# A change to a kernel

A Trainium2 kernel in raw Bass. Each change is traced through the code before it is run; then its result is given, and at the end why.

## The inputs

From the reference program:

~~~python
D_MODEL = 1024
BATCH = 1
SEQ = 2048
DEPTH = 1
N_MIXERS = 4
BLOCK = 128
EPS = 1e-6
SB_HEADS = 16
SB_HEAD_DIM = D_MODEL // SB_HEADS
SB_WIDTH = SB_HEADS * SB_HEAD_DIM
GM_WIDTH = 2 * D_MODEL
GM_CHUNK = 128
GM_GROUPS = 16
CV_WIDTH = 2 * D_MODEL
CV_KERNEL = 31
FX_HEADS = 16
FX_HEAD_DIM = D_MODEL // FX_HEADS
FX_WIDTH = FX_HEADS * FX_HEAD_DIM
kernel_name = "hybrid_sb_gmlp_conv_fox_trunk"
_drawn_inputs = setup_inputs
def setup_inputs(seed: int = 0) -> dict:
    key = jax.random.key(seed)
    ks = iter(jax.random.split(key, 32))
    nA, nB, nC, nD = _layer_counts()
    f32 = jnp.float32
    def nrm(shape, scale):
        return jax.random.normal(next(ks), shape, f32) * scale
    def gain(n, width):
        return 1.0 + nrm((n, width), 0.02)
    d_in = D_MODEL ** -0.5
    return {
        "x": nrm((BATCH, SEQ, D_MODEL), 1.0),
        "a_norm": gain(nA, D_MODEL),
        "a_w_in": nrm((nA, D_MODEL, 4 * SB_WIDTH), d_in),
        "a_w_out": nrm((nA, SB_WIDTH, D_MODEL), SB_WIDTH ** -0.5),
        "b_norm": gain(nB, D_MODEL),
        "b_w_in": nrm((nB, D_MODEL, 3 * GM_WIDTH), d_in),
        "b_v_ln_g": gain(nB, GM_WIDTH),
        "b_v_ln_b": nrm((nB, GM_WIDTH), 0.02),
        "b_w_s": nrm((nB, GM_GROUPS, GM_CHUNK, GM_CHUNK), GM_CHUNK ** -0.5),
        "b_b_s": 1.0 + nrm((nB, GM_GROUPS, GM_CHUNK), 0.1),
        "b_w_out": nrm((nB, GM_WIDTH, D_MODEL), GM_WIDTH ** -0.5),
        "c_norm": gain(nC, D_MODEL),
        "c_w_in": nrm((nC, D_MODEL, 3 * CV_WIDTH), d_in),
        "c_conv_w": nrm((nC, CV_KERNEL, CV_WIDTH), CV_KERNEL ** -0.5),
        "c_conv_b": nrm((nC, CV_WIDTH), 0.02),
        "c_ln_g": gain(nC, CV_WIDTH),
        "c_ln_b": nrm((nC, CV_WIDTH), 0.02),
        "c_w_out": nrm((nC, CV_WIDTH, D_MODEL), CV_WIDTH ** -0.5),
        "d_norm": gain(nD, D_MODEL),
        "d_w_in": nrm((nD, D_MODEL, 4 * FX_WIDTH + FX_HEADS), d_in),
        "d_b_f": 3.0 + nrm((nD, FX_HEADS), 0.5),
        "d_w_out": nrm((nD, FX_WIDTH, D_MODEL), FX_WIDTH ** -0.5),
        "final_norm": 1.0 + nrm((D_MODEL,), 0.02),
    }
def setup_inputs(seed=0):
    import zlib
    import numpy as np
    out = dict(_drawn_inputs(seed))
    spreads = {}
    factors = {'a_norm': 4.658, 'final_norm': 2.825}
    for name, (base, spread) in spreads.items():
        noise = np.random.default_rng([zlib.crc32(name.encode()), seed]).standard_normal(out[name].shape)
        drawn = base * np.exp(spread * noise) if base else spread * noise
        out[name] = __import__('jax').numpy.asarray(drawn.astype(out[name].dtype))
    for name, factor in factors.items():
        out[name] = (out[name] * factor).astype(out[name].dtype)
    return out
~~~

## The kernel

This version passes the check below. Parts that the changes do not touch are left out, as marked.

~~~python
import concourse.bass as bass
from concourse import mybir
from contextlib import ExitStack
F32 = mybir.dt.float32
F32R = mybir.dt.float32r
BF16 = mybir.dt.bfloat16
ALU = mybir.AluOpType
ACT = mybir.ActivationFunctionType
P = 128
S = 2048
D = 1024
H = 16
DH = D // H
KT = D // P
NB = S // P
CH = 512
NC = S // CH
CB = CH // P
EPS = 1e-6
Z_SCALE = DH ** -0.5
HD = D // 2
HH = H // 2
GB = 2
GT = GB * P
SCRATCH = 1024
KB = 1024
AT_IDENT = SCRATCH + 128
AT_HT_HI = AT_IDENT + 512
AT_HT_LO = AT_HT_HI + 64 * KB
BASE = AT_HT_LO + 64 * KB
AT_W = [(BASE + 8 * KB * b, BASE + 8 * KB * b + 4 * KB) for b in range(2)]
AT_Y = BASE + 16 * KB
AT_X = BASE + 24 * KB
AT_U = BASE + 32 * KB
AT_RT = BASE + 56 * KB
AT_DV = BASE + 68 * KB
AT_OST = BASE + 80 * KB
AT_A = BASE + 84 * KB
AT_B = BASE + 86 * KB
AT_MASK = BASE + 88 * KB
AT_VT = BASE + 90 * KB
AT_SMALL = AT_VT + 512
AT_WV = [(BASE, BASE + 16 * KB), (BASE + 32 * KB, BASE + 48 * KB)]
AT_XT = [BASE + 64 * KB, BASE + 68 * KB, BASE + 72 * KB]
AT_XROW = [BASE + 76 * KB, BASE + 84 * KB]
AT_VST = AT_OST
AT_JUNK = BASE + 92 * KB
AT_VFIRST = AT_U + 16 * KB
AT_PAIR = BASE + 76 * KB
AT_WO_HI = AT_HT_HI
AT_WO_LO = AT_HT_LO
AT_SLOT = [(AT_HT_HI + 32 * KB, AT_HT_HI + 40 * KB, AT_HT_LO + 32 * KB),
           (AT_HT_HI + 48 * KB, AT_HT_HI + 56 * KB, AT_HT_LO + 48 * KB)]
AT_SLOT += [(BASE + at * KB, BASE + (at + 8) * KB, BASE + (at + 16) * KB) for at in (0, 24, 48)]
AT_XAGAIN = [AT_HT_LO + 40 * KB, AT_HT_LO + 44 * KB, BASE + 72 * KB, BASE + 76 * KB]
AT_NORM_ROW = AT_HT_LO + 56 * KB
AT_JUNK2 = AT_HT_LO + 60 * KB
AT_STAT2 = AT_HT_LO + 62 * KB
def place(nc, name, shape, dt, offset):
    return nc.alloc_sbuf_tensor_at(name, shape, dt, offset=offset)
def as_f32(ap):
    return ap.bitcast(F32)
QPM = 3 * KT
LAST_G = KT - 2
def column_tiles():
    tiles = []
    for i in range(KT):
        tiles += [("k", i), ("q", i)]
        if i >= 2:
            tiles.append(("g", i - 2))
    return tiles + [("g", i) for i in range(LAST_G, KT)]
def projection_groups():
    number = {tile: n for n, tile in enumerate(TILES)}
    order = []
    for i in range(KT):
        k, q = number["k", i], number["q", i]
        order += [(k, 0), (q, 0), (k, 1)] if i == 0 else [(k, 0), (k, 1), (q, 0)]
        order += [(k, 2), (k, 3), (q, 1), (q, 2), (q, 3)]
        if i >= 2:
            order += [(number["g", i - 2], c) for c in range(NC)]
    first, last = number["g", LAST_G], number["g", KT - 1]
    return order + [(first, 0), (first, 1), (last, 0), (last, 1), (first, 2), (last, 2), (first, 3), (last, 3)]
TILES = column_tiles()
GROUPS = projection_groups()
NT = len(TILES)
NG = len(GROUPS)
GROUP_OF = {(TILES[t][0], TILES[t][1], c): g for g, (t, c) in enumerate(GROUPS)}
FIRST_G = [min(g for g, (t, _) in enumerate(GROUPS) if t == n) for n in range(NT)]
FINAL_G = [max(g for g, (t, _) in enumerate(GROUPS) if t == n) for n in range(NT)]
def stores_through(g):
    return sum(16 if TILES[t][0] == "g" else 32 for t, _ in GROUPS[:g + 1])
GATES_STORED = stores_through(NG - 1)
def column_tile_index(tile):
    kind, pair = tile
    return {"q": 0, "k": KT, "g": 2 * KT}[kind] + pair
STEPS = [(h, c, j, r) for h in range(H) for c in range(NC) for j in range(c, NC) for r in range(CB)]
HS = len(STEPS) // H
NS = len(STEPS)
LEAD_SCORES = 9
LEAD_TURN = 2
LEAD_SCAN = 6
RU, RZ, RT, RO, RP = 3, 2, 3, 2, 2
TURN_AFTER = 4
BEFORE = 4
LEAD_FILL = 6
FILL_NUM, FILL_DEN = 697, 200
def filled(n):
    made = BEFORE * QPM + LEAD_FILL * min(n + 1 + LEAD_SCORES, LEAD_SCORES)
    return min(made + max(n + 1, 0) * FILL_NUM // FILL_DEN, NG * QPM)
def done_step(g):
    n = -LEAD_SCORES - 1
    while filled(n) < (g + 1) * QPM:
        n += 1
    return n
DONE = [done_step(g) for g in range(NG)]
LOAD_W = {DONE[FINAL_G[t - 2]] + 1: t for t in range(2, NT)}
HI_W = {n + 5: t for n, t in LOAD_W.items()}
LO_W = {n + 7: t for n, t in LOAD_W.items()}
GROUPS_DONE = {n: [g for g in range(BEFORE, NG) if DONE[g] == n] for n in range(-LEAD_SCORES, NS + 8)}
WO_FROM = DONE[GROUP_OF["g", KT - 1, 1]] + 1
def each_head(offsets):
    return {max(HS * h + at, -LEAD_SCORES): (h, j) for h in range(H) for j, at in enumerate(offsets) if h or j > 1}
PAIR_LOAD = each_head((-17, -14, -10, -3))
PAIR_DIF = each_head((-14, -11, -7, 0))
PAIR_HI = each_head((-12, -9, -5, 2))
PAIR_LO = each_head((-10, -7, -3, 4))
TG = S // GT
OUTM = GB * 2 * QPM
RG = len(AT_SLOT)
RX = len(AT_XAGAIN)
SHORT_FROM = DONE[GROUP_OF["g", KT - 1, 2]] + 1
REST_FROM = max(DONE[NG - 1] + 1, NS - HS + 4 * CB + 3)
PIECE = 2
PIECES = KT // PIECE
PIECE_STEP = [SHORT_FROM + 5, SHORT_FROM + 7, SHORT_FROM + 9, REST_FROM + 2] + [REST_FROM + 5 + 2 * i for i in range(PIECES)]
SUM_AT = {n: i for i, n in enumerate(PIECE_STEP)}
GATE_AT = {n + 2: i for i, n in enumerate(PIECE_STEP)}
LOW_AT = {n + 4: i for i, n in enumerate(PIECE_STEP)}
OUT_FROM = REST_FROM + 5
OUT_FILL = 6
def out_filled(n):
    return min(max(n + 1 - OUT_FROM, 0) * OUT_FILL, OUTM)
def score_cols(m):
    _, c, j, r = STEPS[m]
    return r * P if j == c else 0
def sigma_block(m):
    _, c, j, r = STEPS[m]
    return CB - 1 - r if j == c else r
def turn_width(m):
    _, c, j, _ = STEPS[m]
    return (sigma_block(m) + 1) * P if j == c else CH
def chunk_end(m):
    h, c, j, r = STEPS[m]
    return NC * h + c if j == NC - 1 and r == CB - 1 else None
def inside(m):
    return 0 <= m < NS
CHAIN = 5
def rms_chain(nc, dve, chain, count, mean_sq, root, recip, tmp):
    def link(ins):
        nonlocal count
        ins.then_inc(chain, 1)
        count = count + 1
        dve.wait_ge(chain, count)
    link(nc.vector.reciprocal(recip, root))
    link(nc.vector.tensor_tensor(tmp, recip, recip, ALU.mult))
    link(nc.vector.tensor_tensor(tmp, tmp, mean_sq, ALU.mult))
    link(nc.vector.tensor_scalar(tmp, tmp, -0.5, 1.5, ALU.mult, ALU.add))
    link(nc.vector.tensor_tensor(recip, recip, tmp, ALU.mult))
    return count
def all_stages(nc, x, xT, a_norm, w_v, w_qkg, w_out, v_dram, qk_hi, qk_lo, g_dram, o_hi, o_lo,
                         final_norm, out):
    with ExitStack() as ctx:
        def sem(name):
            return ctx.enter_context(nc.semaphore(name))
        def sems(name, count):
            return [sem(f"{name}{n}") for n in range(count)]
        ident = place(nc, "ident", [P, P], F32, AT_IDENT)
# ... lines 178 to 204 left out
        rt_lo = [place(nc, f"r_turned_lo{n}", [P, CH], F32R, AT_RT + 4 * KB * n + 2 * KB) for n in range(RT)]
        o_st = [place(nc, f"o_stage{n}", [P, CH], F32, AT_OST + 2 * KB * n) for n in range(RO)]
        unbroken = place(nc, "unbroken", [P, CH], F32, AT_MASK)
        vT = place(nc, "v_first_T", [P, KT, NB], F32, AT_VT)
        wo_hi = place(nc, "wo_hi", [P, KT, D], F32R, AT_WO_HI)
        wo_lo = place(nc, "wo_lo", [P, KT, D], F32R, AT_WO_LO)
        wo_raw = place(nc, "w_out_raw", [P, KT, D], F32, AT_WO_LO)
        oa = [place(nc, f"o_part_hi{n}", [P, KT, GT], F32, at[0]) for n, at in enumerate(AT_SLOT)]
        ob = [place(nc, f"o_part_lo{n}", [P, KT, GT], F32, at[1]) for n, at in enumerate(AT_SLOT)]
        gt = [place(nc, f"gate{n}", [P, KT, GT], F32, at[2]) for n, at in enumerate(AT_SLOT)]
        m_hi = [place(nc, f"gated_hi{n}", [P, KT, GT], F32R, at[1]) for n, at in enumerate(AT_SLOT)]
        m_lo = [place(nc, f"gated_lo{n}", [P, KT, GT], F32R, at[2]) for n, at in enumerate(AT_SLOT)]
        xy = [place(nc, f"x_again{n}", [P, D], F32, at) for n, at in enumerate(AT_XAGAIN)]
# ... lines 218 to 221 left out
        def pb(name):
            return ctx.enter_context(nc.psum_tensor(name, [P, CH], F32))
# ... lines 224 to 262 left out
        s_plo = sem("made_lo_ready")
# ... lines 264 to 269 left out
        s_t = sem("turned")
        s_hi = sem("r_hi_ready")
        s_lo = sem("r_lo_ready")
        s_dvused = sem("dv_chunk_used")
        s_o = sem("o_ready")
        s_ost = sem("o_evacuated")
        s_woraw = sems("w_out_raw_loaded", KT)
        s_wohi = sem("w_out_hi_ready")
        s_wolo = sem("w_out_lo_ready")
        s_oout = sems("o_stored", RO)
        s_gst = sem("made_stored")
        s_in = sems("group_loaded", RG)
        s_first = sem("first_group_last_k_loaded")
        s_psum = sem("piece_summed")
        s_pstart = sem("piece_started")
        s_pgated = sem("piece_gated")
# ... lines 286 to 304 left out
        def block_of(s):
            return s // CB, slice((s % CB) * P, (s % CB + 1) * P)
        def piece_ks(i):
            k = i % PIECES * PIECE
            return slice(k, k + PIECE)
        def y_banks(n):
            return y_ps[max(n - 1, 0) % len(y_ps)]
        def quarter(q):
            return slice(2 * q, 2 * q + 2)
        def v_stored(eng, v):
            eng.wait_ge(s_vout[v % 2], sum(32 if n % NB else 16 for n in range(v % 2, v + 1, 2)))
        def dv_free(eng, h, j):
            if h and j < NC - 1:
                eng.wait_ge(s_dvused, (NC - 1) * (h - 1) + j + 1)
            if h and j == NC - 1:
                eng.wait_ge(s_o, NC * h)
        with nc.Block() as block:
            @block.sync
            def _(sp):
                def load_x(s):
                    if s >= 2:
                        sp.wait_ge(s_sumsq, s - 1)
                    sp.dma_start(xrow[s % 2][:], x[s * P:(s + 1) * P, :]).then_inc(s_x[s % 2], 16)
                def load_xT(n):
                    if n >= 3:
                        sp.wait_ge(s_hlo, n - 2)
                    sp.dma_start(xt[n % 3][:], xT[n % NB]).then_inc(s_xT[n % 3], 16)
                def load_wv(f, q):
                    sp.dma_start(wv_raw[f][:, quarter(q), :], w_v[f, :, quarter(q), :]).then_inc(s_wvraw[f][q], 16)
                def load_pair(h, j):
                    d = NC * h + j
                    if d >= 2:
                        sp.wait_ge(s_dlo, d - 1)
                    blocks = slice(j * CB, (j + 1) * CB)
                    sp.dma_start(va[d % 2][:], v_dram[h, 0:P, blocks, :]).then_inc(s_va[d % 2], 16)
                    sp.dma_start(vb[d % 2][:], v_dram[h, 1:P + 1, blocks, :]).then_inc(s_va[d % 2], 16)
                def load_w(t):
                    if t >= 2:
                        sp.wait_ge(s_p, FINAL_G[t - 2] + 1)
                    sp.dma_start(w_raw[t % 2][:], w_qkg[column_tile_index(TILES[t])]).then_inc(s_wraw[t % 2], 16)
                def load_k(h, j):
                    sp.wait_ge(s_gst, stores_through(GROUP_OF["k", h // 2, j]))
                    if h:
                        sp.wait_ge(s_z, STEPS.index((h - 1, j, j, CB - 1)) + 1)
                    rows, cols = slice(D + h * DH, D + (h + 1) * DH), slice(j * CH, (j + 1) * CH)
                    sp.dma_start(as_f32(k_parts[0:DH, cols]), qk_hi[rows, cols]).then_inc(s_k[j], 16)
                    sp.dma_start(as_f32(k_parts[DH:P, cols]), qk_lo[rows, cols]).then_inc(s_k[j], 16)
                def load_q(h, c):
                    sp.wait_ge(s_gst, stores_through(GROUP_OF["q", h // 2, c]))
                    before = (h, c - 2) if c >= 2 else (h - 1, c + 2)
                    if before[0] >= 0:
                        sp.wait_ge(s_z, STEPS.index((*before, NC - 1, CB - 1)) + 1)
                    rows, cols = slice(h * DH, (h + 1) * DH), slice(c * CH, (c + 1) * CH)
                    for tile, top, bottom in ((q_parts, qk_hi, qk_lo), (q_swapped, qk_lo, qk_hi)):
                        sp.dma_start(as_f32(tile[c % 2][0:DH, :]), top[rows, cols]).then_inc(s_q[c % 2], 16)
                        sp.dma_start(as_f32(tile[c % 2][DH:P, :]), bottom[rows, cols]).then_inc(s_q[c % 2], 16)
                def chunk_stored(c):
                    sp.wait_ge(s_oout[c % RO], 32 * ((NC * (H - 1) + c) // RO + 1))
                def load_group(t, k, loaded):
                    rows, cols = slice(k.start * P, k.stop * P), slice(t * GT, (t + 1) * GT)
                    for tile, src in ((oa, o_hi), (ob, o_lo), (gt, g_dram)):
                        sp.dma_start(tile[t % RG][:, k, :], src[rows, cols].rearrange("(k p) t -> p k t", p=P)).then_inc(loaded, 16)
                def load_xy(b):
                    if b >= RX:
                        sp.wait_ge(s_stored[b % RX], 16 * (b // RX))
                    sp.dma_start(xy[b % RX][:], x[b * P:(b + 1) * P, :]).then_inc(s_xy[b % RX], 16)
                sp.dma_start(norm_col[:], a_norm).then_inc(s_norm, 16)
                load_wv(0, 0)
                load_xT(0)
                sp.wait_ge(s_wvraw[0][0], 16)
                load_xT(1)
                load_wv(0, 1)
                load_wv(0, 2)
                load_x(0)
# ... lines 379 to 387 left out
                sp.wait_ge(s_zero, 1)
                sp.dma_start(v_dram[:, P, NB - 1, :], zeros[:]).then_inc(s_zrow, 16)
                for s in range(NB):
                    load_xT(NB + s)
                    if s == 3:
                        sp.wait_ge(s_v, NB)
                        load_w(0)
                        load_w(1)
                sp.wait_ge(s_v, 2 * NB)
                for v in range(2 * NB - 2, 2 * NB):
                    v_stored(sp, v)
                sp.wait_ge(s_zrow, 16)
                sp.dma_start(v_first[:].rearrange("t (h n) -> t h n", h=H),
                             v_dram[:, 0, :, :].rearrange("h t n -> t h n")).then_inc(s_vfirst, 16)
                load_pair(0, 0)
                load_pair(0, 1)
# ... lines 404 to 407 left out
                for n in range(-LEAD_SCORES, NS):
# ... lines 409 to 427 left out
                            load_k(h, 3)
                            load_q(h, 1)
                        if at == 12:
                            load_q(h, 2)
                        if at == 19:
                            load_q(h, 3)
                    if WO_FROM <= n < WO_FROM + KT:
                        k = n - WO_FROM
                        if k == 0:
                            sp.wait_ge(s_p, GROUP_OF["g", KT - 1, 1] + 1)
                        sp.dma_start(wo_raw[:, k, :], w_out[k * P:(k + 1) * P, :]).then_inc(s_woraw[k], 16)
                    if n == SHORT_FROM:
                        sp.wait_ge(s_p, GROUP_OF["g", KT - 1, 2] + 1)
                        sp.wait_ge(s_gst, stores_through(GROUP_OF["g", KT - 1, 0]))
                        for par in range(2):
                            sp.wait_ge(s_oout[par], 32 * (H - 2) * NC // 2)
                        load_group(0, slice(0, KT - 1), s_in[0])
                    if n == SHORT_FROM + 2:
                        for b in range(2):
                            load_xy(b)
                    if n == REST_FROM:
                        chunk_stored(0)
                        load_group(0, slice(KT - 1, KT), s_first)
                        sp.wait_ge(s_p, NG)
                        load_group(1, slice(0, KT), s_in[1])
                        sp.dma_start(norm_row[:], final_norm.rearrange("(a n) -> a n", a=1).to_broadcast([P, D])).then_inc(s_nrow, 16)
                    if n == NS - LEAD_SCORES:
                        sp.wait_ge(s_z, NS)
                        sp.wait_ge(s_gst, GATES_STORED)
                        chunk_stored(1)
                        load_group(2, slice(0, KT), s_in[2])
                    if n == NS - 1:
                        sp.wait_ge(s_t, NS)
                        load_group(3, slice(0, KT), s_in[3])
                sp.wait_ge(s_o, H * NC)
                load_xy(2)
                load_xy(3)
# ... lines 465 to 478 left out
            def _(pool):
                nc.gpsimd.memset(ident[:], 0.0).then_inc(s_ident, 1)
                pool.wait_ge(s_ident, 1)
                nc.gpsimd.affine_select(out=ident[:], in_=ident[:], compare_op=ALU.not_equal, fill=1.0, base=0,
                                        pattern=[[-1, P]], channel_multiplier=1).then_inc(s_ident, 1)
                nc.gpsimd.memset(unbroken[:], 1.0).then_inc(s_const, 1)
                pool.wait_ge(s_const, 1)
                nc.gpsimd.affine_select(out=unbroken[:], in_=unbroken[:], compare_op=ALU.is_ge, fill=0.0, base=0,
                                        pattern=[[-1, CH]], channel_multiplier=1).then_inc(s_const, 1)
                pool.wait_ge(s_norm, 16)
                for t in range(NT):
                    pool.wait_ge(s_wraw[t % 2], 16 * (t // 2 + 1))
                    for k in range(KT):
                        last = nc.gpsimd.tensor_scalar(w_raw[t % 2][:, k, :], w_raw[t % 2][:, k, :], norm_col[:, k:k + 1], None, ALU.mult)
                    last.then_inc(s_wnormed, 1)
                for k in range(KT):
                    pool.wait_ge(s_wohi, k + 1)
                    nc.gpsimd.tensor_tensor(wo_lo[:, k, :], wo_raw[:, k, :], as_f32(wo_hi[:, k, :]), ALU.subtract).then_inc(s_wolo, 1)
                for t in range(2, TG):
                    pool.wait_ge(s_in[t % RG], 48 * (t // RG + 1))
                    nc.gpsimd.tensor_tensor(oa[t % RG][:], oa[t % RG][:], ob[t % RG][:], ALU.add).then_inc(s_sum, 1)
                    pool.wait_ge(s_sum, t - 1)
                    blocks = oa[t % RG][:].rearrange("p k (b t) -> p k b t", t=P)
                    start_v = vT[:, :, t * GB:(t + 1) * GB].unsqueeze(3).to_broadcast([P, KT, GB, P])
                    nc.gpsimd.tensor_tensor(blocks, blocks, start_v, ALU.add).then_inc(s_start, 1)
            @block.tensor
            def _(pe):
                def turn_scale(s):
                    c, tok = block_of(s)
                    pe.wait_ge(s_chain, CHAIN * (s + 1))
                    nc.tensor.transpose(row_ps[c][:, tok], scale[:, s:s + 1].to_broadcast([P, P]), ident[:]).then_inc(s_row, 1)
                def products(v, ks):
# ... lines 511 to 577 left out
                def weigh(m):
                    h, c, j, r = STEPS[m]
                    w = turn_width(m)
                    if c == 0 and r == 0:
                        pe.wait_ge(s_dlo, NC * h + j + 1)
                    begin, end = j == c and r == 0, j == NC - 1 and r == CB - 1
                    if begin and NC * h + c:
                        pe.wait_ge(s_ost, NC * h + c)
                    pe.wait_ge(s_lo, m + 1)
                    weights = dv_head[:, j * CB + sigma_block(m), :]
                    nc.tensor.matmul(o_ps[:, 0:w], weights, rt_hi[m % RT][:, 0:w], start=begin, stop=False)
                    last = nc.tensor.matmul(o_ps[:, 0:w], weights, rt_lo[m % RT][:, 0:w], start=False, stop=end)
                    if end:
                        last.then_inc(s_o, 1)
                    elif j == c and r == CB - 1:
                        last.then_inc(s_dvused, 1)
                def put_out(start, stop):
                    for i in range(start, stop):
                        t, half, m = i // OUTM, i // QPM, i % QPM
                        n, f, k = half // 2, half % 2, m // 3
                        if i == 0:
                            pe.wait_ge(s_wolo, KT)
                            pe.wait_ge(s_plo, NG)
                        if half == 0 and m % (3 * PIECE) == 0:
                            pe.wait_ge(s_plow, k // PIECE + 1)
                        if i == OUTM:
                            pe.wait_ge(s_plow, 2 * PIECES)
                        if t >= 2 and i % OUTM == 0:
                            pe.wait_ge(s_mlo, t - 1)
                        if m == 0 and n == 1:
                            pe.wait_ge(s_res, f + 1)
                        if m == 0 and n >= len(y_ps) + 1:
                            pe.wait_ge(s_res, 2 * (n - len(y_ps)) + f + 1)
                        a, b = ((m_hi, wo_hi), (m_hi, wo_lo), (m_lo, wo_hi))[m % 3]
                        tok = slice(n % GB * P, (n % GB + 1) * P)
# ... lines 613 to 636 left out
            def _(act):
                def square(s):
                    act.wait_ge(s_x[s % 2], 16 * (s // 2 + 1))
                    if s:
                        act.wait_ge(s_sumsq, s)
                    nc.scalar.activation(junk[:], xrow[s % 2][:], ACT.Square, accum_out=stat[:, s, 0:1]).then_inc(s_sumsq, 1)
                def root(s):
                    act.wait_ge(s_mean, s + 1)
                    nc.scalar.activation(stat[:, s, 2:3], stat[:, s, 1:2], ACT.Sqrt).then_inc(s_root, 1)
                def h_hi(n):
                    c, tok = block_of(n % NB)
                    if n < NB:
                        act.wait_ge(s_xT[n % 3], 16 * (n // 3 + 1))
                    else:
                        act.wait_ge(s_scaled, n - NB + 1)
                        act.wait_ge(s_v, n + 1)
                    nc.scalar.activation(hT_hi[:, c, :, tok], xt[n % 3][:], ACT.Copy).then_inc(s_hhi, 1)
                def wv_high(f, q):
                    act.wait_ge(s_wvraw[f][q], 16)
                    for k in range(2 * q, 2 * q + 2):
                        last = nc.scalar.activation(wv_hi[f][:, k, :], wv_raw[f][:, k, :], ACT.Copy, scale=norm_col[:, k:k + 1])
                    last.then_inc(s_wvhi, 1)
# ... lines 659 to 671 left out
                def dv_hi(h, j):
                    d = NC * h + j
                    act.wait_ge(s_dif, d + 1)
                    dv_free(act, h, j)
                    nc.scalar.activation(dv_head[:, j * CB:(j + 1) * CB, 0:DH], va[d % 2][:], ACT.Copy).then_inc(s_dhi, 1)
                def weight_hi(t):
                    act.wait_ge(s_wnormed, t + 1)
                    nc.scalar.activation(w_hi[t % 2][:], w_raw[t % 2][:], ACT.Copy).then_inc(s_whi, 1)
                def made_high(g):
                    kind = TILES[GROUPS[g][0]][0]
                    act.wait_ge(s_p, g + 1)
                    if g:
                        act.wait_ge(s_gst, stores_through(g - 1))
                    if kind == "g":
                        nc.scalar.activation(as_f32(made_hi[:]), p_ps[g % RP][:], ACT.Sigmoid).then_inc(s_phi, 1)
                    else:
                        nc.scalar.activation(made_hi[:], p_ps[g % RP][:], ACT.Copy).then_inc(s_phi, 1)
                def store_made(g):
                    t, c = GROUPS[g]
                    kind, pair = TILES[t]
                    cols = slice(c * CH, (c + 1) * CH)
                    row = pair * P + (D if kind == "k" else 0)
                    act.wait_ge(s_plo, g + 1)
                    if kind == "g":
                        act.dma_start(g_dram[row:row + P, cols], as_f32(made_lo[:])).then_inc(s_gst, 16)
                    else:
                        act.dma_start(qk_hi[row:row + P, cols], as_f32(made_hi[:])).then_inc(s_gst, 16)
                        act.dma_start(qk_lo[row:row + P, cols], as_f32(made_lo[:])).then_inc(s_gst, 16)
                def stick(m):
                    w = CH - score_cols(m)
                    act.wait_ge(s_z, m + 1)
                    nc.scalar.activation(u_t[(m // CB) % RU][STEPS[m][3]][:, 0:w], z_ps[m % RZ][:, 0:w],
                                         ACT.Sigmoid, scale=-Z_SCALE).then_inc(s_u, 1)
                def hi(m):
                    w = turn_width(m)
                    act.wait_ge(s_t, m + 1)
                    nc.scalar.activation(rt_hi[m % RT][:, 0:w], t_ps[m % RT][:, 0:w], ACT.Copy).then_inc(s_hi, 1)
                def empty(e):
                    act.wait_ge(s_o, e + 1)
                    if e >= RO:
                        act.wait_ge(s_oout[e % RO], 32 * (e // RO))
                    nc.scalar.activation(o_st[e % RO][:], o_ps[:], ACT.Copy).then_inc(s_ost, 1)
                def store_o(e):
                    h, c = e // NC, e % NC
                    rows, cols = slice(h * DH, (h + 1) * DH), slice(c * CH, (c + 1) * CH)
                    act.wait_ge(s_ost, e + 1)
                    act.dma_start(o_hi[rows, cols], o_st[e % RO][0:DH, :]).then_inc(s_oout[e % RO], 16)
                    act.dma_start(o_lo[rows, cols], o_st[e % RO][DH:P, :]).then_inc(s_oout[e % RO], 16)
                def piece_start(i):
                    t, k = i // PIECES, piece_ks(i)
                    act.wait_ge(s_psum, i + 1)
                    for j in range(k.start, k.stop):
                        for b in range(GB):
                            part = oa[t][:, j, b * P:(b + 1) * P]
                            first = t * GB + b
                            last = nc.scalar.activation(part, part, ACT.Identity, bias=vT[:, j, first:first + 1])
                    last.then_inc(s_pstart, 1)
                def piece_high(i):
                    t, k = i // PIECES, piece_ks(i)
                    act.wait_ge(s_pgated, i + 1)
                    nc.scalar.activation(m_hi[t][:, k, :], oa[t][:, k, :], ACT.Copy).then_inc(s_phigh, 1)
                def gated_high(t):
                    act.wait_ge(s_gated, t - 1)
                    nc.scalar.activation(m_hi[t % RG][:], oa[t % RG][:], ACT.Copy).then_inc(s_mhi, 1)
                def y_root(n):
                    act.wait_ge(s_ymean, n + 1)
                    nc.scalar.activation(stat2[:, n % RX, 2:3], stat2[:, n % RX, 1:2], ACT.Sqrt).then_inc(s_yroot, 1)
# ... lines 739 to 780 left out
                empty_v(NB - 1)
                for s in range(NB):
                    empty_v(NB + s)
                    h_hi(NB + s)
                    if s in (7, 9):
                        weight_hi((s - 7) // 2)
                made_high(0)
                store_made(0)
                made_high(1)
                store_made(1)
                dv_hi(0, 0)
                dv_hi(0, 1)
                for g in range(2, BEFORE):
                    made_high(g)
                    store_made(g)
                act.wait_ge(s_vturned, 1)
                nc.scalar.activation(vT[:].rearrange("p k b -> p (k b)"), t_ps[2][:, 0:KT * NB], ACT.Copy).then_inc(s_vT, 1)
                for v in range(2 * NB - 2, 2 * NB):
                    v_stored(act, v)
                for n in range(-LEAD_SCORES, NS + 2):
                    ended = chunk_end(n - 1) if inside(n - 1) else None
                    if ended is not None:
                        empty(ended)
                    if inside(n + LEAD_SCORES):
                        stick(n + LEAD_SCORES)
                    if ended is not None:
                        store_o(ended)
                    if inside(n + LEAD_TURN):
                        hi(n + LEAD_TURN)
                    for g in GROUPS_DONE.get(n - 3, []):
                        store_made(g)
                    for g in GROUPS_DONE[n]:
                        made_high(g)
                    if n in HI_W:
                        weight_hi(HI_W[n])
                    if n in PAIR_HI:
                        dv_hi(*PAIR_HI[n])
                    if n in SUM_AT:
                        piece_start(SUM_AT[n])
                    if n in GATE_AT:
                        piece_high(GATE_AT[n])
                    k = (n - WO_FROM - 3) // 2
                    if (n - WO_FROM) % 2 and 0 <= k < KT:
                        act.wait_ge(s_woraw[k], 16)
                        nc.scalar.activation(wo_hi[:, k, :], wo_raw[:, k, :], ACT.Copy).then_inc(s_wohi, 1)
                for t in range(1, TG):
                    if t + 1 < TG:
                        gated_high(t + 1)
                    for b in range(GB):
                        finish(GB * (t - 1) + b)
                for n in range(GB * (TG - 1), NB - 1):
# ... lines 832 to 834 left out
            def _(dve):
                def mean(s):
                    dve.wait_ge(s_sumsq, s + 1)
                    nc.vector.tensor_scalar(stat[:, s, 1:2], stat[:, s, 0:1], 1.0 / D, EPS, ALU.mult, ALU.add).then_inc(s_mean, 1)
                def chain(s):
                    dve.wait_ge(s_root, s + 1)
                    rms_chain(nc, dve, s_chain, CHAIN * s, stat[:, s, 1:2], stat[:, s, 2:3], scale[:, s:s + 1], stat[:, s, 3:4])
# ... lines 842 to 848 left out
                def h_lo(n):
                    c, tok = block_of(n % NB)
                    dve.wait_ge(s_hhi, n + 1)
                    nc.vector.tensor_tensor(hT_lo[:, c, :, tok], xt[n % 3][:], as_f32(hT_hi[:, c, :, tok]),
                                            ALU.subtract).then_inc(s_hlo, 1)
                def wv_low(f, q):
                    dve.wait_ge(s_wvhi, 4 * f + q + 1)
                    for k in range(2 * q, 2 * q + 2):
                        last = nc.vector.scalar_tensor_tensor(wv_lo[f][:, k, :], wv_raw[f][:, k, :], norm_col[:, k:k + 1],
                                                              as_f32(wv_hi[f][:, k, :]), ALU.mult, ALU.subtract)
                    last.then_inc(s_wvlo, 1)
                def dif(h, j):
                    d = NC * h + j
                    dve.wait_ge(s_va[d % 2], 32 * (d // 2 + 1))
                    nc.vector.tensor_tensor(va[d % 2][:], vb[d % 2][:], va[d % 2][:], ALU.subtract).then_inc(s_dif, 1)
                def dv_low(h, j):
                    d = NC * h + j
                    dve.wait_ge(s_dhi, d + 1)
                    blocks = slice(j * CB, (j + 1) * CB)
                    nc.vector.tensor_tensor(dv_head[:, blocks, DH:P], va[d % 2][:], as_f32(dv_head[:, blocks, 0:DH]),
                                            ALU.subtract).then_inc(s_dlo, 1)
                def weight_lo(t):
                    dve.wait_ge(s_whi, t + 1)
                    nc.vector.tensor_tensor(w_lo[t % 2][:], w_raw[t % 2][:], as_f32(w_hi[t % 2][:]), ALU.subtract).then_inc(s_wlo, 1)
                def made_low(g):
                    kind = TILES[GROUPS[g][0]][0]
                    dve.wait_ge(s_phi, g + 1)
                    if kind == "g":
                        nc.vector.tensor_tensor(as_f32(made_lo[:]), p_ps[g % RP][:], as_f32(made_hi[:]), ALU.mult).then_inc(s_plo, 1)
                    else:
                        nc.vector.tensor_tensor(made_lo[:], p_ps[g % RP][:], as_f32(made_hi[:]), ALU.subtract).then_inc(s_plo, 1)
                def scan(m):
                    _, c, j, r = STEPS[m]
# ... lines 882 to 890 left out
                def lo(m):
                    w = turn_width(m)
                    dve.wait_ge(s_hi, m + 1)
                    nc.vector.tensor_tensor(rt_lo[m % RT][:, 0:w], t_ps[m % RT][:, 0:w],
                                            as_f32(rt_hi[m % RT][:, 0:w]), ALU.subtract).then_inc(s_lo, 1)
                def piece_sum(i):
                    t, k = i // PIECES, piece_ks(i)
                    dve.wait_ge(s_in[t], 48)
                    if i == PIECES - 1:
                        dve.wait_ge(s_first, 48)
                    nc.vector.tensor_tensor(oa[t][:, k, :], oa[t][:, k, :], ob[t][:, k, :], ALU.add).then_inc(s_psum, 1)
                def piece_gate(i):
                    t, k = i // PIECES, piece_ks(i)
                    dve.wait_ge(s_pstart, i + 1)
                    nc.vector.tensor_tensor(oa[t][:, k, :], oa[t][:, k, :], gt[t][:, k, :], ALU.mult).then_inc(s_pgated, 1)
                def piece_low(i):
                    t, k = i // PIECES, piece_ks(i)
                    dve.wait_ge(s_phigh, i + 1)
                    nc.vector.tensor_tensor(m_lo[t][:, k, :], oa[t][:, k, :], as_f32(m_hi[t][:, k, :]), ALU.subtract).then_inc(s_plow, 1)
                def gated(t):
                    dve.wait_ge(s_start, t - 1)
                    nc.vector.tensor_tensor(oa[t % RG][:], oa[t % RG][:], gt[t % RG][:], ALU.mult).then_inc(s_gated, 1)
                def gated_low(t):
                    dve.wait_ge(s_mhi, t - 1)
                    nc.vector.tensor_tensor(m_lo[t % RG][:], oa[t % RG][:], as_f32(m_hi[t % RG][:]), ALU.subtract).then_inc(s_mlo, 1)
# ... lines 916 to 955 left out
                for s in range(NB):
                    if s + 1 < NB:
                        scaled(s + 1)
                    h_lo(NB + s)
                    if s in (7, 9):
                        weight_lo((s - 7) // 2)
                made_low(0)
                made_low(1)
                dif(0, 0)
                dif(0, 1)
                dv_low(0, 0)
                dv_low(0, 1)
                for g in range(2, BEFORE):
                    made_low(g)
                dve.wait_ge(s_const, 2)
                for n in range(-LEAD_SCORES, NS + 2):
                    for g in GROUPS_DONE.get(n - 2, []):
                        made_low(g)
                    if inside(n + LEAD_SCAN):
                        scan(n + LEAD_SCAN)
                    if inside(n):
                        lo(n)
# ... lines 978 to 1006 left out
def stick_breaking_layer(nc, x, xT, a_norm, w_v, w_qkg, w_out, final_norm, out):
    def scratch(name, shape, dt):
        return nc.dram_tensor(name, shape, dt, kind="Internal").ap()
    v_dram = scratch("v_rows", [H, P + 1, NB, DH], F32)
    qk_hi = scratch("qk_hi_cols", [2 * D, S], F32)
    qk_lo = scratch("qk_lo_cols", [2 * D, S], F32)
    g_dram = scratch("gate_cols", [D, S], F32)
    o_hi = scratch("o_hi_cols", [D, S], F32)
    o_lo = scratch("o_lo_cols", [D, S], F32)
    all_stages(nc, x, xT, a_norm, w_v, w_qkg, w_out, v_dram, qk_hi, qk_lo, g_dram, o_hi, o_lo, final_norm, out)
def kernel(**inputs):
    import numpy as np
    import concourse.bacc as bacc
    from concourse.bass_utils import run_bass_kernel_spmd
    w_in = np.asarray(inputs["a_w_in"])[0]
    w_v = w_in[:, 2 * D:3 * D].reshape(KT, P, D // CH, CH).transpose(2, 1, 0, 3)
    w_qkg = np.concatenate([w_in[:, :2 * D], w_in[:, 3 * D:]], axis=1).reshape(KT, P, 3 * KT, P).transpose(2, 1, 0, 3)
    x = np.ascontiguousarray(np.asarray(inputs["x"])[0, ::-1])
    arrays = {
        "in_x": x,
        "in_xT": np.ascontiguousarray(x.reshape(NB, P, KT, P).transpose(0, 3, 2, 1)),
        "in_a_norm": np.ascontiguousarray(np.asarray(inputs["a_norm"])[0].reshape(KT, P).T),
        "in_w_v": np.ascontiguousarray(w_v),
        "in_w_qkg": np.ascontiguousarray(w_qkg),
        "in_w_out": np.ascontiguousarray(np.asarray(inputs["a_w_out"])[0]),
        "in_final_norm": np.ascontiguousarray(np.asarray(inputs["final_norm"])),
    }
    nc = bacc.Bacc("TRN2", target_bir_lowering=False, num_devices=1, dynamic_dma_scratch_size=SCRATCH)
    args = [nc.dram_tensor(name, a.shape, mybir.dt.from_np(a.dtype), kind="ExternalInput").ap() for name, a in arrays.items()]
    out = nc.dram_tensor("out", (S, D), F32, kind="ExternalOutput").ap()
    stick_breaking_layer(nc, *args, out)
    result = run_bass_kernel_spmd(nc, [arrays], core_ids=[0]).results[0]["out"]
    return np.ascontiguousarray(result[::-1])[None]
~~~

## The check

Each version is built for the chip and then run in the instruction-level simulator with its race detector on. The run must end, and the outputs must be finite and agree with the reference within bounds. A version can fail by a data race, a semaphore race, a deadlock, NaN or inf, wrong values, a read of memory that it has not written, or a refusal by the build. The simulator fills memory that was never written with NaN and refuses most reads of bytes that still belong to an earlier tile. The race detector takes semaphore waits and drains, with what follows from them, as order. Queue order serves between TensorE's matmuls and transposes, except in the row-tile case below; on another engine it does not order a compute instruction's write after an earlier compute instruction's read, whatever the distance. It also counts as data races, when nothing orders them, two engines on one PSUM bank and 32-partition quadrant, reads included; two matmuls from different row tiles of one tiling mode into one bank and quadrant; and two Pool instructions in which different Q7 cores both read or both write the same 16 partitions, the cores being counted from each operand's start partition. A wait on an engine's compute instruction covers its earlier compute instructions. Most reads of SBUF or PSUM bytes last written under another tensor's name are refused, padding included.

## Change 1, to the kernel above

~~~diff
--- before.py
+++ after.py
@@ -47,6 +47,7 @@
 AT_JUNK = BASE + 92 * KB
 AT_VFIRST = AT_U + 16 * KB
 AT_PAIR = BASE + 76 * KB
+AT_WSTAGE = BASE + 16 * KB
 AT_WO_HI = AT_HT_HI
 AT_WO_LO = AT_HT_LO
 AT_SLOT = [(AT_HT_HI + 32 * KB, AT_HT_HI + 40 * KB, AT_HT_LO + 32 * KB),
@@ -79,7 +80,7 @@
         if i >= 2:
             order += [(number["g", i - 2], c) for c in range(NC)]
     first, last = number["g", LAST_G], number["g", KT - 1]
-    return order + [(first, 0), (first, 1), (last, 0), (last, 1), (first, 2), (last, 2), (first, 3), (last, 3)]
+    return order + [(first, 2), (first, 0), (last, 2), (last, 0), (first, 1), (last, 1), (first, 3), (last, 3)]
 TILES = column_tiles()
 GROUPS = projection_groups()
 NT = len(TILES)
@@ -103,7 +104,7 @@
 TURN_AFTER = 4
 BEFORE = 4
 LEAD_FILL = 6
-FILL_NUM, FILL_DEN = 697, 200
+FILL_NUM, FILL_DEN = 677, 200
 def filled(n):
     made = BEFORE * QPM + LEAD_FILL * min(n + 1 + LEAD_SCORES, LEAD_SCORES)
     return min(made + max(n + 1, 0) * FILL_NUM // FILL_DEN, NG * QPM)
@@ -118,6 +119,7 @@
 LO_W = {n + 7: t for n, t in LOAD_W.items()}
 GROUPS_DONE = {n: [g for g in range(BEFORE, NG) if DONE[g] == n] for n in range(-LEAD_SCORES, NS + 8)}
 WO_FROM = DONE[GROUP_OF["g", KT - 1, 1]] + 1
+WO_AT = {WO_FROM + k: k for k in range(KT)}
 def each_head(offsets):
     return {max(HS * h + at, -LEAD_SCORES): (h, j) for h in range(H) for j, at in enumerate(offsets) if h or j > 1}
 PAIR_LOAD = each_head((-17, -14, -10, -3))
@@ -129,14 +131,16 @@
 RG = len(AT_SLOT)
 RX = len(AT_XAGAIN)
 SHORT_FROM = DONE[GROUP_OF["g", KT - 1, 2]] + 1
-REST_FROM = max(DONE[NG - 1] + 1, NS - HS + 4 * CB + 3)
+LAST_K_FROM = NS - HS + 4 * CB + 3
+REST_FROM = DONE[NG - 1] + 1
 PIECE = 2
 PIECES = KT // PIECE
-PIECE_STEP = [SHORT_FROM + 5, SHORT_FROM + 7, SHORT_FROM + 9, REST_FROM + 2] + [REST_FROM + 5 + 2 * i for i in range(PIECES)]
+PIECE_STEP = [SHORT_FROM + 4, SHORT_FROM + 8, SHORT_FROM + 12, LAST_K_FROM + 4] + [REST_FROM + at for at in (6, 7, 8, 10)]
+LAST_PIECE_STEP = PIECE_STEP[-1] + 4
 SUM_AT = {n: i for i, n in enumerate(PIECE_STEP)}
 GATE_AT = {n + 2: i for i, n in enumerate(PIECE_STEP)}
 LOW_AT = {n + 4: i for i, n in enumerate(PIECE_STEP)}
-OUT_FROM = REST_FROM + 5
+OUT_FROM = REST_FROM
 OUT_FILL = 6
 def out_filled(n):
     return min(max(n + 1 - OUT_FROM, 0) * OUT_FILL, OUTM)
@@ -167,7 +171,7 @@
     link(nc.vector.tensor_scalar(tmp, tmp, -0.5, 1.5, ALU.mult, ALU.add))
     link(nc.vector.tensor_tensor(recip, recip, tmp, ALU.mult))
     return count
-def all_stages(nc, x, xT, a_norm, w_v, w_qkg, w_out, v_dram, qk_hi, qk_lo, g_dram, o_hi, o_lo,
+def all_stages(nc, x, xT, a_norm, w_v, w_qkg, w_out, wo_parts, v_dram, qk_hi, qk_lo, g_dram, o_hi, o_lo,
                          final_norm, out):
     with ExitStack() as ctx:
         def sem(name):
@@ -208,7 +212,9 @@
         vT = place(nc, "v_first_T", [P, KT, NB], F32, AT_VT)
         wo_hi = place(nc, "wo_hi", [P, KT, D], F32R, AT_WO_HI)
         wo_lo = place(nc, "wo_lo", [P, KT, D], F32R, AT_WO_LO)
-        wo_raw = place(nc, "w_out_raw", [P, KT, D], F32, AT_WO_LO)
+        stage_raw = [place(nc, f"w_out_raw{n}", [P, D], F32, AT_WSTAGE + 4 * KB * n) for n in range(2)]
+        stage_lo = [place(nc, f"w_out_lo{n}", [P, D], F32R, AT_WSTAGE + 4 * KB * n) for n in range(2)]
+        stage_hi = [place(nc, f"w_out_hi{n}", [P, D], F32R, AT_WSTAGE + 8 * KB + 4 * KB * n) for n in range(2)]
         oa = [place(nc, f"o_part_hi{n}", [P, KT, GT], F32, at[0]) for n, at in enumerate(AT_SLOT)]
         ob = [place(nc, f"o_part_lo{n}", [P, KT, GT], F32, at[1]) for n, at in enumerate(AT_SLOT)]
         gt = [place(nc, f"gate{n}", [P, KT, GT], F32, at[2]) for n, at in enumerate(AT_SLOT)]
@@ -273,9 +279,11 @@
         s_dvused = sem("dv_chunk_used")
         s_o = sem("o_ready")
         s_ost = sem("o_evacuated")
-        s_woraw = sems("w_out_raw_loaded", KT)
+        s_woraw = sems("w_out_raw_loaded", 2)
         s_wohi = sem("w_out_hi_ready")
         s_wolo = sem("w_out_lo_ready")
+        s_wost = sems("w_out_parts_stored", 2)
+        s_wo = sem("w_out_parts_loaded")
         s_oout = sems("o_stored", RO)
         s_gst = sem("made_stored")
         s_in = sems("group_loaded", RG)
@@ -342,6 +350,15 @@
                     if t >= 2:
                         sp.wait_ge(s_p, FINAL_G[t - 2] + 1)
                     sp.dma_start(w_raw[t % 2][:], w_qkg[column_tile_index(TILES[t])]).then_inc(s_wraw[t % 2], 16)
+                def load_out_weight(k):
+                    if k >= 2:
+                        sp.wait_ge(s_wost[k % 2], 32 * (k // 2))
+                    sp.dma_start(stage_raw[k % 2][:], w_out[k * P:(k + 1) * P, :]).then_inc(s_woraw[k % 2], 16)
+                def store_out_weight(k):
+                    rows = slice(k * P, (k + 1) * P)
+                    sp.wait_ge(s_wolo, k + 1)
+                    sp.dma_start(wo_parts[0][rows, :], as_f32(stage_hi[k % 2][:])).then_inc(s_wost[k % 2], 16)
+                    sp.dma_start(wo_parts[1][rows, :], as_f32(stage_lo[k % 2][:])).then_inc(s_wost[k % 2], 16)
                 def load_k(h, j):
                     sp.wait_ge(s_gst, stores_through(GROUP_OF["k", h // 2, j]))
                     if h:
@@ -368,8 +385,8 @@
                     if b >= RX:
                         sp.wait_ge(s_stored[b % RX], 16 * (b // RX))
                     sp.dma_start(xy[b % RX][:], x[b * P:(b + 1) * P, :]).then_inc(s_xy[b % RX], 16)
+                load_wv(0, 0)
                 sp.dma_start(norm_col[:], a_norm).then_inc(s_norm, 16)
-                load_wv(0, 0)
                 load_xT(0)
                 sp.wait_ge(s_wvraw[0][0], 16)
                 load_xT(1)
@@ -393,6 +410,12 @@
                         sp.wait_ge(s_v, NB)
                         load_w(0)
                         load_w(1)
+                    if 0 <= s - 5 < KT:
+                        store_out_weight(s - 5)
+                    if 0 <= s - 4 < KT:
+                        load_out_weight(s - 4)
+                for n in range(2):
+                    sp.wait_ge(s_wost[n], 32 * (KT // 2))
                 sp.wait_ge(s_v, 2 * NB)
                 for v in range(2 * NB - 2, 2 * NB):
                     v_stored(sp, v)
@@ -431,27 +454,30 @@
                             load_q(h, 2)
                         if at == 19:
                             load_q(h, 3)
-                    if WO_FROM <= n < WO_FROM + KT:
-                        k = n - WO_FROM
+                    if n in WO_AT:
+                        k = WO_AT[n]
                         if k == 0:
                             sp.wait_ge(s_p, GROUP_OF["g", KT - 1, 1] + 1)
-                        sp.dma_start(wo_raw[:, k, :], w_out[k * P:(k + 1) * P, :]).then_inc(s_woraw[k], 16)
+                        for tile, parts in ((wo_hi, wo_parts[0]), (wo_lo, wo_parts[1])):
+                            sp.dma_start(as_f32(tile[:, k, :]), parts[k * P:(k + 1) * P, :]).then_inc(s_wo, 16)
                     if n == SHORT_FROM:
                         sp.wait_ge(s_p, GROUP_OF["g", KT - 1, 2] + 1)
-                        sp.wait_ge(s_gst, stores_through(GROUP_OF["g", KT - 1, 0]))
+                        sp.wait_ge(s_gst, stores_through(GROUP_OF["g", LAST_G - 1, NC - 1]))
                         for par in range(2):
-                            sp.wait_ge(s_oout[par], 32 * (H - 2) * NC // 2)
-                        load_group(0, slice(0, KT - 1), s_in[0])
+                            sp.wait_ge(s_oout[par], 32 * 2 * LAST_G * NC // 2)
+                        load_group(0, slice(0, LAST_G), s_in[0])
                     if n == SHORT_FROM + 2:
                         for b in range(2):
                             load_xy(b)
+                    if n == LAST_K_FROM:
+                        sp.wait_ge(s_gst, stores_through(GROUP_OF["g", KT - 1, 0]))
+                        chunk_stored(0)
+                        load_group(0, slice(LAST_G, KT), s_first)
                     if n == REST_FROM:
-                        chunk_stored(0)
-                        load_group(0, slice(KT - 1, KT), s_first)
                         sp.wait_ge(s_p, NG)
                         load_group(1, slice(0, KT), s_in[1])
                         sp.dma_start(norm_row[:], final_norm.rearrange("(a n) -> a n", a=1).to_broadcast([P, D])).then_inc(s_nrow, 16)
-                    if n == NS - LEAD_SCORES:
+                    if n == NS - 2:
                         sp.wait_ge(s_z, NS)
                         sp.wait_ge(s_gst, GATES_STORED)
                         chunk_stored(1)
@@ -491,9 +517,6 @@
                     for k in range(KT):
                         last = nc.gpsimd.tensor_scalar(w_raw[t % 2][:, k, :], w_raw[t % 2][:, k, :], norm_col[:, k:k + 1], None, ALU.mult)
                     last.then_inc(s_wnormed, 1)
-                for k in range(KT):
-                    pool.wait_ge(s_wohi, k + 1)
-                    nc.gpsimd.tensor_tensor(wo_lo[:, k, :], wo_raw[:, k, :], as_f32(wo_hi[:, k, :]), ALU.subtract).then_inc(s_wolo, 1)
                 for t in range(2, TG):
                     pool.wait_ge(s_in[t % RG], 48 * (t // RG + 1))
                     nc.gpsimd.tensor_tensor(oa[t % RG][:], oa[t % RG][:], ob[t % RG][:], ALU.add).then_inc(s_sum, 1)
@@ -596,7 +619,9 @@
                         t, half, m = i // OUTM, i // QPM, i % QPM
                         n, f, k = half // 2, half % 2, m // 3
                         if i == 0:
-                            pe.wait_ge(s_wolo, KT)
+                            pe.wait_ge(s_wo, 32 * KT)
+                            pe.wait_ge(s_plo, NG - 1)
+                        if i == QPM:
                             pe.wait_ge(s_plo, NG)
                         if half == 0 and m % (3 * PIECE) == 0:
                             pe.wait_ge(s_plow, k // PIECE + 1)
@@ -697,6 +722,9 @@
                     else:
                         act.dma_start(qk_hi[row:row + P, cols], as_f32(made_hi[:])).then_inc(s_gst, 16)
                         act.dma_start(qk_lo[row:row + P, cols], as_f32(made_lo[:])).then_inc(s_gst, 16)
+                def out_weight_hi(k):
+                    act.wait_ge(s_woraw[k % 2], 16 * (k // 2 + 1))
+                    nc.scalar.activation(stage_hi[k % 2][:], stage_raw[k % 2][:], ACT.Copy).then_inc(s_wohi, 1)
                 def stick(m):
                     w = CH - score_cols(m)
                     act.wait_ge(s_z, m + 1)
@@ -784,6 +812,9 @@
                     h_hi(NB + s)
                     if s in (7, 9):
                         weight_hi((s - 7) // 2)
+                    k = s - 4
+                    if 0 <= k < KT:
+                        out_weight_hi(k)
                 made_high(0)
                 store_made(0)
                 made_high(1)
@@ -797,7 +828,7 @@
                 nc.scalar.activation(vT[:].rearrange("p k b -> p (k b)"), t_ps[2][:, 0:KT * NB], ACT.Copy).then_inc(s_vT, 1)
                 for v in range(2 * NB - 2, 2 * NB):
                     v_stored(act, v)
-                for n in range(-LEAD_SCORES, NS + 2):
+                for n in range(-LEAD_SCORES, LAST_PIECE_STEP + 1):
                     ended = chunk_end(n - 1) if inside(n - 1) else None
                     if ended is not None:
                         empty(ended)
@@ -809,7 +840,7 @@
                         hi(n + LEAD_TURN)
                     for g in GROUPS_DONE.get(n - 3, []):
                         store_made(g)
-                    for g in GROUPS_DONE[n]:
+                    for g in GROUPS_DONE.get(n, []):
                         made_high(g)
                     if n in HI_W:
                         weight_hi(HI_W[n])
@@ -819,10 +850,6 @@
                         piece_start(SUM_AT[n])
                     if n in GATE_AT:
                         piece_high(GATE_AT[n])
-                    k = (n - WO_FROM - 3) // 2
-                    if (n - WO_FROM) % 2 and 0 <= k < KT:
-                        act.wait_ge(s_woraw[k], 16)
-                        nc.scalar.activation(wo_hi[:, k, :], wo_raw[:, k, :], ACT.Copy).then_inc(s_wohi, 1)
                 for t in range(1, TG):
                     if t + 1 < TG:
                         gated_high(t + 1)
@@ -867,6 +894,10 @@
                     blocks = slice(j * CB, (j + 1) * CB)
                     nc.vector.tensor_tensor(dv_head[:, blocks, DH:P], va[d % 2][:], as_f32(dv_head[:, blocks, 0:DH]),
                                             ALU.subtract).then_inc(s_dlo, 1)
+                def out_weight_lo(k):
+                    dve.wait_ge(s_wohi, k + 1)
+                    nc.vector.tensor_tensor(stage_lo[k % 2][:], stage_raw[k % 2][:], as_f32(stage_hi[k % 2][:]),
+                                            ALU.subtract).then_inc(s_wolo, 1)
                 def weight_lo(t):
                     dve.wait_ge(s_whi, t + 1)
                     nc.vector.tensor_tensor(w_lo[t % 2][:], w_raw[t % 2][:], as_f32(w_hi[t % 2][:]), ALU.subtract).then_inc(s_wlo, 1)
@@ -959,6 +990,8 @@
                     h_lo(NB + s)
                     if s in (7, 9):
                         weight_lo((s - 7) // 2)
+                    if 0 <= s - 4 < KT:
+                        out_weight_lo(s - 4)
                 made_low(0)
                 made_low(1)
                 dif(0, 0)
@@ -968,7 +1001,7 @@
                 for g in range(2, BEFORE):
                     made_low(g)
                 dve.wait_ge(s_const, 2)
-                for n in range(-LEAD_SCORES, NS + 2):
+                for n in range(-LEAD_SCORES, LAST_PIECE_STEP + 1):
                     for g in GROUPS_DONE.get(n - 2, []):
                         made_low(g)
                     if inside(n + LEAD_SCAN):
@@ -1013,7 +1046,8 @@
     g_dram = scratch("gate_cols", [D, S], F32)
     o_hi = scratch("o_hi_cols", [D, S], F32)
     o_lo = scratch("o_lo_cols", [D, S], F32)
-    all_stages(nc, x, xT, a_norm, w_v, w_qkg, w_out, v_dram, qk_hi, qk_lo, g_dram, o_hi, o_lo, final_norm, out)
+    wo_parts = [scratch(f"w_out_{part}_rows", [D, D], F32) for part in ("hi", "lo")]
+    all_stages(nc, x, xT, a_norm, w_v, w_qkg, w_out, wo_parts, v_dram, qk_hi, qk_lo, g_dram, o_hi, o_lo, final_norm, out)
 def kernel(**inputs):
     import numpy as np
     import concourse.bacc as bacc
~~~

### Trace

1. Hunks in order.
 - Constants: `AT_WSTAGE = BASE + 16 * KB`; the last eight groups are reordered; fill rate 697 becomes 677 per 200; `WO_AT`, `LAST_K_FROM`, `REST_FROM`, `PIECE_STEP`, `LAST_PIECE_STEP`, `OUT_FROM`.
 - Tensors and semaphores: `stage_raw`, `stage_lo`, `stage_hi` (two slots of 4 KiB each); DRAM `wo_parts`; `s_woraw` falls from KT to 2; `s_wost` and `s_wo` are new.
 - SP: `load_out_weight` and `store_out_weight`; the `norm_col` load swaps places with `load_wv(0, 0)`; staging in the `s` loop; `wo_hi`/`wo_lo` loads; group 0 is split at `LAST_G`; group 2 moves to `NS - 2`.
 - Pool: the `wo_lo` loop goes.
 - PE: `put_out` waits on `s_wo`, then `s_plo` in two stages.
 - ACT and DVE: `out_weight_hi` and `out_weight_lo`; loops run to `LAST_PIECE_STEP`.

2. Schedule numbers. HS = 40, NS = 640, NG = 96, QPM = 24. `filled(-1)` is 96 + 54 = 150. Group 95 needs 2154 more: (n+1) >= 636.34, so DONE[95] = 636. Likewise 94 gives 629, 93 gives 622, 92 gives 615, 91 gives 607, 90 gives 600, 89 gives 593 and 88 gives 586. The order is 88 (g6,2), 89 (g6,0), 90 (g7,2), 91 (g7,0), 92 (g6,1), 93 (g7,1), 94 (g6,3), 95 (g7,3). So WO_FROM = 623, SHORT_FROM = 601, LAST_K_FROM = 619, REST_FROM = 637. The pieces are 605, 609, 613, 623, 643, 644, 645, 647, and LAST_PIECE_STEP = 651. SP's loop ends at 639, so 637, 638 and 639 all fire.

3. Does staging overwrite live data? BASE+16..32 KiB is the second half of `AT_WV[0]`, then `AT_Y` and `AT_X`. The first staging DMA is at s = 4, after `sp.wait_ge(s_v, NB)` at s = 3, so half 0's products are done. The attention tiles are loaded only after both `s_wost[n]` reach 128, on the same SP stream. ACT writes `stage_hi` only after `s_woraw`, which follows that SP wait. This overlap is ordered.

4. Staging loop. k = 0: load at s = 4; ACT waits 16; DVE waits `s_wohi` 1 and writes `stage_lo` over `stage_raw` in place; SP at s = 5 waits `s_wolo` 1 and stores both parts. k = 2: the load waits `s_wost[0]` 32, so both slot tiles are free, and ACT's write is behind that load. k = 7: load at s = 11 after `s_wost[1]` 96, store at s = 12. Each parity semaphore has one raw load in flight, and its 32-count pair is waited for in full before the next pair. Names match: DMA writes `stage_raw`, DVE reads it, the store reads `stage_lo`. DVE and ACT operands are SBUF fp32/fp32r.

5. Can staging deadlock? SP at s = 5 needs DVE's `out_weight_lo(0)`, after `h_lo(NB + 4)`; its xT block was issued at s = 4. ACT at s = 4 waits for a raw load already issued. `load_w` at s = 3 precedes `weight_hi` at s = 7. No wait points forward in SP's stream.

6. The `norm_col` move: `s_norm` still goes to 16. Pool waits on it in print; ACT's wait for it is in lines left out. The move changes issue order only, and a completion wait does not depend on that order, as the Trainium skill's DMA page says of two DMAs.

7. `wo_hi`/`wo_lo` reload. They cover the first 32 KiB of each hT half, chunks 0 and 1. SP waits `s_p` 94, past (g7,1), after which only chunk 3 remains to be read. The DRAM sources were stored and both `s_wost` waited. Sixteen DMAs of 16 give 256, matching `32 * KT`. Removing the Pool loop also removes its `s_wohi` wait; `s_wohi`/`s_wolo` now reach only 8 each, in staging.

8. Slot 0 and the split. It occupies hT chunk 2; SP waits `s_p` 91, past (g7,2), the last user of chunk 2. The load takes k = 0..5, heads 0 to 11, that is chunks e < 48: 24 of each parity, and `32 * 2 * LAST_G * NC // 2` is 32*24. `empty(48)` itself waits 32*24 before another store on that semaphore, so the count is not filled early. Gates 0..5 are covered by `stores_through` of (g5,3). k = 6, 7 wait for (g7,0)'s store, which includes (g6,0), and for chunk e = 60. Piece 3 is exactly k = 6, 7 and waits `s_first` 48. It closes.

9. Later groups. Slot 1 and `norm_row` lie in chunk 3, behind `s_p` 96; group 1 needs columns 256..511, attention chunk 0, already waited. Group 2 uses BASE..24 KiB, behind `s_p` 96 and `s_z` NS; chunk e = 61 ended at step 627. SP at 638 waits for the last gate store, which ACT issues at 639 after DVE's `made_low(95)` at 638. ACT there needs no later SP load. No cycle.

10. Piece order. ACT: start 4 at 643, start 5 at 644, start 6 then high 4 at 645, high 5 at 646, start 7 then high 6 at 647, high 7 at 649. DVE lows fall at 647, 648, 649 and 651. Every wait points at an equal or earlier step and counters rise in piece order. `m_hi` over `ob` follows `s_pgated`; `m_lo` over `gt` follows `s_phigh`. DVE's placement of the piece calls is in lines left out.

11. Output matmuls. `out_filled` runs 637 to 652. i = 0 needs `s_plo` 95, so `p_ps[0]` (g = 94) has been read; i = 24 needs 96, so `p_ps[1]` has been read. This is right if f = 0 takes bank 0; the `y_ps` definition is not printed. i = 48 waits `s_res` 1, and DVE's remaining steps up to 651 need only ACT pieces, SP loads and PE's earlier output matmuls.

12. Does PE's unchanged loop end before 652? Its range and the call of `put_out`, like the placement of `residual`, are in lines left out. A loop ending near NS with a tail from a fixed `OUTM` would skip matmuls; a tail from the last `out_filled` would not. The printed lines decide neither, so this stays an open risk.

13. Slower filling against loads. (q7,3) is group 83, DONE 551, stored by ACT at 554; head 14's chunk 3 scores are issued near 587. (q0,3) is group 7, at step 12, against scores near 27. Pairs 1 to 6 have more room than pair 7. `load_w(23)` follows (g5,3) at 579, its low part is at 587, and g7 starts after group 89 at 593.

14. No printed line yields a fault. The riskiest new access is the stage DMA over the half-0 V weights, closed by `sp.wait_ge(s_v, NB)`; the next is `put_out` with the fp32 parts, closed by `s_wo` 256. The remaining doubt is the unprinted PE and DVE tail after `OUT_FROM` moved, which would show as a hang. The forecast is a pass.

Verdict before the run: it passes the check (chance of passing: 70 in 100).

### Result

The version passed the check.

## Why change 1 passed

A near version deadlocked:

~~~text
DeadlockException: Deadlock detected!
simulate(): machine quiescent with 53 timeline(s) still parked — deadlock:
  core 0 I-12856: parked on SemWait { wait: SyncWait { sync_type: semaphore, id: 163, ant_name: Some("w_out_raw_loaded0"), wait_mode: sem_ge_imm, wait_value: Some(32), wait_reg: None }, receive_overhead_ns: 8 }
  core 0 I-1301: parked on SemWait { wait: SyncWait { sync_type: semaphore, id: 140, ant_name: Some("w_raw_loaded0"), wait_mode: sem_ge_imm, wait_value: Some(32), wait_reg: None }, receive_overhead_ns: 35 }
[cut]
~~~

From that version to this one:

~~~diff
--- before.py
+++ after.py
@@ -411,8 +411,8 @@
                         load_w(0)
                         load_w(1)
+                    if 0 <= s - 5 < KT:
+                        store_out_weight(s - 5)
                     if 0 <= s - 4 < KT:
                         load_out_weight(s - 4)
-                    if 0 <= s - 6 < KT:
-                        store_out_weight(s - 6)
                 for n in range(2):
                     sp.wait_ge(s_wost[n], 32 * (KT // 2))
~~~

The easiest place to break was SP's staging loop. `load_out_weight(k)` waits `s_wost[k % 2]` for `32 * (k // 2)`, and only `store_out_weight`, on the same SP stream, raises that semaphore. The store of slice k - 2 must therefore stand before the load of slice k.

Here `store_out_weight(s - 5)` precedes `load_out_weight(s - 4)`. At s = 6 the load of slice 2 waits for 32 on `s_wost[0]`, and the store of slice 0 was issued at s = 5. At s = 11 slice 7 waits for 96, after slices 1, 3 and 5 were stored.

The near version put `store_out_weight(s - 6)` after the load. At s = 6 SP waits for slice 0's store, which stands next in its own stream, so it never arrives. The message fits: `w_out_raw_loaded0` parked at 32 is likely ACT's `out_weight_hi(2)`, since the raw load of slice 2 was never issued. `w_raw_loaded0` parked at 32 is likely Pool's t = 2, whose `load_w(2)` comes later on SP.

The deciding rule comes from the code: a wait blocks what follows it on its engine.

On a chip. No chip run of this version is shown, and a pass in the simulator leaves that open.

The trace in hindsight. Steps 4 and 5 decided it: step 4 sets slice 0's store at s = 5 and the `s_wost[0]` 32 wait on slice 2's load, and step 5 concludes "No wait points forward in SP's stream". The pair was not tested there by order of issue, and step 14 ranked another access as riskiest.



Steps 3, 10, 11 and 12 leaned on left-out lines: the products behind `s_v`, DVE's piece calls, the `y_ps` banks and PE's tail. The pass settles these for the simulator, including the doubt about matmuls up to step 652.

To carry over. When a double-buffered load waits on a semaphore raised by a store on the same engine's stream, run the loop for the first reuse of a slot and check that the awaited store stands earlier in that stream.
